# A change to a kernel

A Trainium2 kernel in Tile. Each change is traced through the code before it is run; then its result is given, and at the end why.

## The inputs

From the reference program:

~~~python
D_MODEL = 1024
BATCH = 1
SEQ = 256
DEPTH = 2
MIX_W = D_MODEL // 4
N_BRANCH = 4
CHUNK = 64
EPS = 1e-6
ROPE_BASE = 10000.0
CONV_K = 4
RET_HEADS = 4
RET_DK = MIX_W // RET_HEADS
RET_DV = MIX_W // RET_HEADS
SSD_HEADS = 4
SSD_P = MIX_W // SSD_HEADS
SSD_N = 128
SSD_GROUPS = 2
SSD_CONV_CH = MIX_W + 2 * SSD_GROUPS * SSD_N
GLA_HEADS = 4
GLA_DK = MIX_W // (2 * GLA_HEADS)
GLA_DV = MIX_W // GLA_HEADS
GLA_RANK = 16
GLA_TAU = 16.0
ML_HEADS = 4
ML_DK = MIX_W // ML_HEADS
ML_DV = MIX_W // ML_HEADS
D_FF = 2816
N_EXPERTS = 8
TOP_K = 2
EXPERT_FF = 2816
IN_SIZES = (
    MIX_W, MIX_W, MIX_W, MIX_W,
    MIX_W, SSD_CONV_CH, SSD_HEADS,
    GLA_HEADS * GLA_DK, GLA_HEADS * GLA_DK, MIX_W, MIX_W, GLA_RANK,
    2 * MIX_W, MIX_W, MIX_W, ML_HEADS, ML_HEADS,
    N_BRANCH * D_MODEL,
)
IN_COLS = sum(IN_SIZES)
Q_BLOCK = 128
NEG_INF = -1e30
MLA_HEADS = 8
QK_NOPE = 64
QK_ROPE = 32
V_HEAD = 64
Q_LORA = 256
KV_LORA = 128
ROPE_THETA = 10000.0
POOL_GROUPS = 4
def setup_inputs(seed=0):
    out = dict(first_inputs(seed))
    for name, value in second_inputs(seed + 1).items():
        if name != "x":
            out[name + "_2"] = value
    return out
def setup_inputs(seed=0):
    import zlib
    import numpy as np
    out = dict(_drawn_inputs(seed))
    spreads = {}
    factors = {'ret_norm_g': 4.864,
     'gla_norm_g': 2.789,
     'ml_conv_b': 3.07,
     'ml_b_i': 64.0,
     'ml_norm_g': 8.0,
     'g_cq_2': 5.71,
     'g_ckv_2': 3.471}
    for name, (base, spread) in spreads.items():
        noise = np.random.default_rng([zlib.crc32(name.encode()), seed]).standard_normal(out[name].shape)
        drawn = base * np.exp(spread * noise) if base else spread * noise
        out[name] = jnp.asarray(drawn.astype(out[name].dtype))
    for name, factor in factors.items():
        out[name] = (out[name] * factor).astype(out[name].dtype)
    return out
~~~

## The kernel

This version passes the check below. Parts that the changes do not touch are left out, as marked.

~~~python
from contextlib import ExitStack, contextmanager
import numpy as np
import concourse.bass as bass
import concourse.tile as tile
from concourse import mybir
F32 = mybir.dt.float32
F32R = mybir.dt.float32r
I32 = mybir.dt.int32
AF = mybir.ActivationFunctionType
ALU = mybir.AluOpType
AX = mybir.AxisListType
PSUM = bass.MemoryType.PSUM
D = 1024
S = 256
KD = D // 128
FF = 2816
NE = 8
EPS = 1e-6
NEG = -1e30
KH = 2
K2 = KH // 2
def const_tables():
# ... lines 23 to 33 left out
    ang = (t.astype(np.float32)[None, :] * np.tile(inv.astype(np.float32), 4)[:, None]).astype(np.float32)
# ... lines 35 to 59 left out
CBASE = ["U", "L", "ones", "before", "iota1"]
CONE = ["caus", "mneg", "qcos", "qsin", "kcos", "ksin", "gsub", "gblk", "hmask", "bmask"]
CTWO = ["mcos", "msin", "rcnt"]
def pack(parts):
    off, cols, n = {}, [], 0
    for name, a in parts:
        a = np.asarray(a)
        if a.shape[0] < 128:
            a = np.concatenate([a, np.zeros((128 - a.shape[0], a.shape[1]), a.dtype)], 0)
        off[name] = (n, a.shape[1])
        n += a.shape[1]
        cols.append(a)
    return np.ascontiguousarray(np.concatenate(cols, 1)), off
def fm(v):
    return np.ascontiguousarray(v.reshape(-1, 128).T)
def bc(v):
    return np.broadcast_to(v.reshape(1, -1), (128, v.size))
GAINS = [("mix_norm_g", 0), ("mix_norm_g", 1), ("ffn_norm_g", 0), ("ffn_norm_g", 1), ("final_norm_g", None),
# ... lines 78 to 100 left out
class Net:
    def __init__(self, ctx, tc, A, offs, stop=None):
        self.tc, self.nc, self.A, self.offs, self.stop = tc, tc.nc, A, offs, stop
        nc = tc.nc
        self.const = ctx.enter_context(tc.tile_pool(name="const", bufs=1))
        self.wp = ctx.enter_context(tc.tile_pool(name="wp", bufs=1))
        self.act = ctx.enter_context(tc.tile_pool(name="act", bufs=1))
        self.ps = ctx.enter_context(tc.tile_pool(name="ps", bufs=4, space=PSUM))
        lead = self.const.tile([128, A["lead"].shape[1]], F32, name="lead")
        self.x = [self.const.tile([128, D], F32, name=f"x{t}") for t in range(2)]
        self.xss = self.new_ss()
        self.cb = self.const.tile([128, A["cbase"].shape[1]], F32, name="cbase")
# ... lines 113 to 125 left out
        self.cone = self.const.tile([128, 1], F32, name="cone1")
        nc.vector.memset(self.cone, 1.0)
    def mm(self, name="mm"):
        return self.ps.tile([128, 512], F32, tag="mm", name=name)
    def sm(self, name="sm"):
        return self.ps.tile([128, 512], F32, tag="sm", name=name)
    def wload(self, src, width=512):
        nc = self.nc
        srcs = src if isinstance(src, list) else [src]
        k = srcs[0].shape[0] // 128
        n = sum(a.shape[1] for a in srcs)
        out = []
        with self.prio(WPRIO):
            raw = self.wp.tile([128, RAWCOLS], F32, tag="raw", name="raw", bufs=RAWBUFS)
            rv = raw[:, :k * n].rearrange("p (k c) -> p k c", k=k)
            c = 0
            for a in srcs:
                nc.sync.dma_start(rv[:, :, c:c + a.shape[1]], a.rearrange("(k p) c -> p k c", p=128))
                c += a.shape[1]
            for kk in range(k):
                row = []
                for c in range(0, n, width):
                    m = min(width, n - c)
                    hi = self.wp.tile([128, 512], F32R, tag="whi", name="whi", bufs=SPBUFS)
                    lo = self.wp.tile([128, 512], F32R, tag="wlo", name="wlo", bufs=SPBUFS)
                    self.split(hi[:, :m], lo[:, :m], rv[:, kk, c:c + m])
                    row.append((hi, lo))
                out.append(row)
        return out
    @contextmanager
    def prio(self, p):
        old = self.tc.cur_priority
        self.tc.cur_priority = p
        yield
        self.tc.cur_priority = old
    def mm3(self, out, a, b, start, stop):
        mm = self.nc.tensor.matmul
        mm(out, a[0], b[0], start=start, stop=False)
        mm(out, a[1], b[0], start=False, stop=False)
        mm(out, a[0], b[1], start=False, stop=stop)
    def split(self, hi, lo, src, scale=None):
        nc = self.nc
        if scale is None:
            nc.scalar.copy(hi, src)
            nc.vector.tensor_tensor(lo, src, hi.bitcast(F32), ALU.subtract)
        else:
            nc.scalar.activation(hi, src, AF.Copy, scale=scale)
            nc.vector.scalar_tensor_tensor(lo, src, scale, hi.bitcast(F32), ALU.mult, ALU.subtract)
    def rstd(self, ss, inv_n, pool, tag, mul=1.0):
        nc = self.nc
        n = ss.shape[-1]
        v, y, u, z = [pool.tile([128, n], F32, tag="rs" + tag + a, name="rs" + a, bufs=2) for a in "vyuz"]
# ... lines 178 to 190 left out
    def gain(self, src):
        g = self.T([128, D], "gain")
        with self.prio(CPRIO):
            self.nc.sync.dma_start(g, src.partition_broadcast(128))
        return g
    def sumsq(self, src, ss, junk):
        self.nc.scalar.activation(junk[:, :src.shape[-1]], src, AF.Square, accum_out=ss)
    def sq_half(self, src, ss, c, scale=1.0):
        junk = self.act.tile([128, 512], F32, tag="junk", name="junk", bufs=2)
        self.nc.scalar.activation(junk, src, AF.Square, scale=scale, accum_out=ss[:, c:c + 1])
    def new_ss(self):
        return [self.act.tile([128, 2], F32, tag=f"xss{t}", name="xss", bufs=2) for t in range(2)]
    def rstd_of(self, ss):
        s = self.act.tile([128, 1], F32, tag="nss", name="nss", bufs=2)
        self.tt(s, ss[:, 0:1], ss[:, 1:2], ALU.add)
        return self.rstd(s, 1.0 / D, self.act, "n")
    def norm_begin(self, g):
        self.ng = g
        self.nhT = [self.act.tile([128, KD, S], F32R, tag=f"hT{i}", name=f"hT{i}") for i in range(2)]
    def norm_tile(self, t):
        nc, hT, g = self.nc, self.nhT, self.ng
        ts = slice(t * 128, (t + 1) * 128)
        for q in range(0, KD, 4):
            p = self.sm("pT")
            for k in range(4):
                nc.tensor.transpose(p[:, k * 128:(k + 1) * 128], self.x[t][:, (q + k) * 128:(q + k + 1) * 128],
                                    self.ident)
            for k in range(4):
                self.split(hT[0][:, q + k, ts], hT[1][:, q + k, ts], p[:, k * 128:(k + 1) * 128],
                           g[:, q + k:q + k + 1])
    def norm_scale(self, rs=None, feat=True):
        nc = self.nc
        rr = self.act.tile([128, 4], F32, tag="rr", name="rr", bufs=2)
        if rs is None:
            s = self.act.tile([128, 2], F32, tag="nss2", name="nss2", bufs=2)
# ... lines 226 to 230 left out
        if feat:
            rb = self.act.tile([128, S], F32, tag="rb", name="rb", bufs=2)
            dg = self.act.tile([128, S], F32, tag="dg", name="dg")
# ... lines 234 to 242 left out
    def keep_t(self, out, p, t):
        self.nc.scalar.activation(out, p, AF.Copy, scale=self.r[t])
    def keep_f(self, out, p):
        n = p.shape[-1] // S
        rb = self.rb[:p.shape[0]]
        if n == 1:
            self.tt(out, p, rb, ALU.mult)
        else:
            self.tt(out.rearrange("p (a s) -> p a s", a=n), p.rearrange("p (a s) -> p a s", a=n),
                    rb.unsqueeze(1).to_broadcast([p.shape[0], n, S]), ALU.mult)
    def to_T(self, hT, h, t, n, scale=None):
        nc = self.nc
        for q in range(0, n, 4):
            m = min(4, n - q)
            p = self.sm("pT")
            for k in range(m):
                nc.tensor.transpose(p[:, k * 128:(k + 1) * 128], h[:, (q + k) * 128:(q + k + 1) * 128], self.ident)
            pv = p[:, :m * 128].rearrange("p (k i) -> p k i", k=m)
            self.split(hT[0][:, q:q + m, t * 128:(t + 1) * 128], hT[1][:, q:q + m, t * 128:(t + 1) * 128], pv,
                       scale)
    def tok(self, hT, k, t):
        return (hT[0][:, k, t * 128:(t + 1) * 128], hT[1][:, k, t * 128:(t + 1) * 128])
    def gemm(self, hT, src, parts, by_tile=False):
        nc = self.nc
        nK = src.shape[0] // 128
        outs = []
        for p in parts:
            if p[0] == "t":
                outs.append([self.mm(), self.mm()])
            else:
                outs.append(None)
        nf = sum(p[0] == "f" for p in parts)
        fb = self.fb = [self.mm() for _ in range((nf + 1) // 2)]
        j = 0
        for i, p in enumerate(parts):
            if p[0] == "f":
                outs[i] = fb[j // 2][:, (j % 2) * S:(j % 2 + 1) * S]
                j += 1
        if by_tile:
            ws = [self.wload(src[k0 * 128:(k0 + KH) * 128, :]) for k0 in range(0, nK, KH)]
            for t in range(2):
                for k in range(nK):
                    hi, lo = ws[k // KH][k % KH][0]
                    for p, o in zip(parts, outs):
                        cs = slice(p[1], p[1] + p[2])
                        self.mm3(o[t][:, :p[2]], self.tok(hT, k, t), (hi[:, cs], lo[:, cs]), k == 0, k == nK - 1)
            return outs
        for k0 in range(0, nK, KH):
            nk = min(KH, nK - k0)
            w = self.wload(src[k0 * 128:(k0 + nk) * 128, :])
            self.gemm_half(hT, w, k0, nk, nK, parts, outs)
        return outs
    def gemm_half(self, hT, w, k0, nk, nK, parts, outs):
        for kk in range(nk):
            k = k0 + kk
            hi, lo = w[kk][0]
            st, sp = k == 0, k == nK - 1
            jf = 0
            for p, o in zip(parts, outs):
                if p[0] == "t":
                    c0, n = p[1], p[2]
                    for t in range(2):
                        self.mm3(o[t][:, :n], self.tok(hT, k, t),
                                 (hi[:, c0:c0 + n], lo[:, c0:c0 + n]), st, sp)
                else:
                    self.mmf(o, p[1](hi), p[1](lo), hT, k, st and jf % 2 == 0, sp)
                    jf += 1
    def T(self, shape, tag, dt=F32, bufs=1):
        return self.mx.tile(shape, dt, tag=tag, name=tag, bufs=bufs)
    def slot(self, shape, name):
        return self.view(self.mx.tile([128, 512], F32, tag="slot", name=name, bufs=NSLOT), shape)
    def eslot(self, shape, name):
        return self.view(self.mx.tile([128, 512], F32, tag="eslot", name=name, bufs=NESLOT), shape)
    @staticmethod
    def view(t, shape):
        n = int(np.prod(shape[1:]))
        v = t[:shape[0], :n]
        if len(shape) == 3:
            return v.rearrange("p (a b) -> p a b", a=shape[1])
        if len(shape) == 4:
            return v.rearrange("p (a b c) -> p a b c", a=shape[1], b=shape[2])
        return v
    def P(self, name):
        o, w = self.offs[self.pp_name][name + str(self.layer)]
        return self.pp[:, o:o + w]
    def half(self, name):
        o, w = self.offs[self.pp_name][name + str(self.layer)]
        o -= self.offs[self.pp_name]["ssd_conv_b" + str(self.layer)][0]
        return self.convh[:, o:o + w]
    def tt(self, out, a, b, op):
        self.nc.vector.tensor_tensor(out, a, b, op)
    def silu2(self, out, src):
        self.nc.scalar.activation(out, src, AF.Tanh, scale=0.5)
        self.nc.vector.scalar_tensor_tensor(out, out, 1.0, src, ALU.add, ALU.mult)
    def log_sig_parts(self, z, tag, scale=1.0):
        nc = self.nc
        shp = list(z.shape)
        m0, e, ln = [self.T(shp, tag + n) for n in "mel"]
        nc.vector.tensor_scalar(m0, z, 0.0, scale, ALU.min, ALU.mult)
        nc.scalar.activation(e, z, AF.Abs)
        nc.scalar.activation(e, e, AF.Exp, scale=-1.0)
        nc.scalar.activation(ln, e, AF.Ln, bias=self.cone[:, 0:1])
        return m0, e, ln
    def conv_silu(self, src, w, b, taps, out):
        nc = self.nc
        acc = self.T([128, S], "cva", bufs=2)
        sg = self.T([128, S], "cvs", bufs=2)
        nc.scalar.activation(acc, src, AF.Identity, bias=b, scale=w[:, taps - 1:taps])
        for s in range(1, taps):
            nc.vector.scalar_tensor_tensor(acc[:, s:], src[:, :S - s], w[:, taps - 1 - s:taps - s],
                                           acc[:, s:], ALU.mult, ALU.add)
        nc.scalar.activation(sg, acc, AF.Tanh)
        nc.vector.scalar_tensor_tensor(out, sg, 1.0, acc, ALU.add, ALU.mult)
    def head_out(self, o, gate, g, tag, add=0.0):
        nc = self.nc
        sq = self.slot([128, 8, 64], "hsq")
        ss = self.T([128, 8], "hss", bufs=2)
        y = self.slot([128, 8, 64], "hy")
        o8 = o.rearrange("p (a d) -> p a d", d=64)
        nc.scalar.activation(sq, o8, AF.Square)
        nc.vector.tensor_reduce(ss, sq, AX.X, ALU.add)
        r = self.rstd(ss, 1.0 / 64, self.mx, "h", 0.5)
        self.tt(y, o8, r.unsqueeze(2).to_broadcast([128, 8, 64]), ALU.mult)
        yf = y.rearrange("p a d -> p (a d)")
        nc.vector.scalar_tensor_tensor(yf, gate, add, yf, ALU.add, ALU.mult)
        return self.br_T(y.rearrange("p (t a) d -> p t (a d)", t=2), g, 2, tag)
    def br_T(self, y, g, n, tag):
        nc = self.nc
        hl = [self.T([128, n, S], f"{tag}{i}", F32R) for i in range(2)]
        for q in range(0, n, 2):
            p = self.sm("pT")
            for k in range(2):
                for t in range(2):
                    nc.tensor.transpose(p[:, k * S + t * 128:k * S + t * 128 + 128],
                                        y[:, t, (q + k) * 128:(q + k + 1) * 128], self.ident)
            if g is None:
                pv = p.rearrange("p (k s) -> p k s", k=2)
                self.split(hl[0][:, q:q + 2, :], hl[1][:, q:q + 2, :], pv)
            else:
                for k in range(2):
                    self.split(hl[0][:, q + k, :], hl[1][:, q + k, :], p[:, k * S:(k + 1) * S],
                               g[:, q + k:q + k + 1])
        return hl
    def retention(self, qk, vg):
        nc, K = self.nc, self.K
# ... lines 388 to 447 left out
    def ssd(self, szp, xb, bcp, dt):
# ... lines 449 to 463 left out
        R = [self.slot([128, 4, 128], "sR") for _ in range(2)]
# ... lines 465 to 487 left out
        for blk in range(3):
# ... lines 489 to 494 left out
            G = self.slot([128, 2, 2, 128], "sG")
# ... lines 496 to 513 left out
        for t in range(2):
            self.sumsq(y[:, t], ss[:, t:t + 1], sm_[t])
        r = self.rstd(ss, 1.0 / 1024, self.mx, "s", 0.5)
        for t in range(2):
            nc.vector.tensor_scalar(y[:, t], y[:, t], r[:, t:t + 1], None, ALU.mult)
        return self.br_T(y, self.P("ssd_norm_g"), 2, "ys")
    def gla(self, qp, kp, vg, gap):
        nc, K, C = self.nc, self.K, self.C
# ... lines 522 to 533 left out
        m0, _, ln = self.log_sig_parts(p[:, :S], "gl", 1.0 / 16)
# ... lines 535 to 583 left out
        A = []
# ... lines 585 to 612 left out
    def mlstm(self, qkp, vo, lf, ip):
# ... lines 614 to 623 left out
        R = [self.slot([128, 4, 128], "mR") for _ in range(2)]
# ... lines 625 to 633 left out
        m = self.T([128, 2, 4], "mm_")
        mx = self.T([128, 3, 4], "mmx")
        nc.vector.tensor_copy(m.rearrange("p t h -> p (t h)"), pc[:, :8])
        mneg = K["mneg"].unsqueeze(1).to_broadcast([128, 4, 128])
        dms = []
        for blk in range(3):
# ... lines 640 to 645 left out
            else:
                nc.tensor.matmul(p, C["U"], R[blk // 2], start=True, stop=True)
                self.tt(dm, p.rearrange("p (h j) -> p h j", h=4), mneg, ALU.add)
            nc.vector.tensor_reduce(mx[:, blk], dm, AX.X, ALU.max)
            self.tt(m[:, (blk + 1) // 2], m[:, (blk + 1) // 2], mx[:, blk], ALU.max)
            dms.append(dm)
        nm = self.T([128, 2, 4], "mnm")
# ... lines 653 to 658 left out
        for t in range(2):
            nj = 128 * (t + 1)
            for par in range(2):
                p = self.sm()
                r0 = slice(64 * par, 64 * par + 64)
                for hh in range(2):
                    nc.tensor.matmul(p[:, hh * nj:hh * nj + nj], us[0][r0, hh, t * 128:t * 128 + 128], us[1][r0, hh, :nj],
                                     start=True, stop=True)
                pv = p[:, :2 * nj].rearrange("p (h j) -> p h j", h=2)
# ... lines 668 to 678 left out
        nc.scalar.activation(em, nm, AF.Exp)
        nc.vector.scalar_tensor_tensor(den, den, -1.0, den, ALU.mult, ALU.max)
        self.tt(den, den, em, ALU.max)
        nc.vector.reciprocal(den, den)
        sT = []
# ... lines 684 to 694 left out
        for h in range(4):
# ... lines 696 to 698 left out
            nc.tensor.matmul(o[:, os_], sT[2][:, h], v[1][:, hs], start=False, stop=True)
        hh = self.slot([128, 8, 64], "mh")
        self.tt(hh, o.rearrange("p (a d) -> p a d", d=64),
                den.rearrange("p t h -> p (t h)").unsqueeze(2).to_broadcast([128, 8, 64]), ALU.mult)
        return self.head_out(hh.rearrange("p a d -> p (a d)"), gate.rearrange("p t c -> p (t c)"),
                             self.P("ml_norm_g"), "ym", 1.0)
    def gates(self, wg):
        sig = []
        for c in range(2):
            o = self.gemm(self.hT, wg[:, c * 512:(c + 1) * 512], [("t", 0, 512)])[0]
            for t in range(2):
                g = self.T([128, 512], "gate", bufs=NGATE)
                self.nc.scalar.activation(g, o[t], AF.Tanh, scale=self.rh[t])
                sig.append(g)
        return sig
    def merge(self, sig, y, wbr, nk, merged, first, last):
        nc = self.nc
        ws = [self.wload(wbr[k0 * 128:(k0 + K2) * 128, :]) for k0 in range(0, nk, K2)]
        for t in range(2):
            for c in range(2):
                p = self.mm()
                for k in range(nk):
                    self.mm3(p, self.tok(y, k, t), ws[k // K2][k % K2][c], k == 0, k == nk - 1)
                g = sig[c * 2 + t]
                mt = merged[t][:, c * 512:(c + 1) * 512]
                if first:
                    nc.vector.scalar_tensor_tensor(mt, g, 1.0, p, ALU.add, ALU.mult)
                else:
                    nc.vector.scalar_tensor_tensor(g, g, 1.0, p, ALU.add, ALU.mult)
                    (nc.vector if last else nc.gpsimd).tensor_tensor(mt, mt, g, ALU.add)
# ... lines 729 to 732 left out
        def one(k, t, wt, cs=(0, 1)):
            for c in cs:
                self.mm3(ps[t][c], lhs(k, t), wt[0][c], k == 0, k == nK - 1)
        def row(k):
            return self.wload(w[k * 128:(k + 1) * 128, :])
# ... lines 738 to 752 left out
        def last(t, c):
            for k in range(tail, nK):
                one(k, t, ws[k - tail], (c,))
# ... lines 756 to 772 left out
    def adder(self, r=None):
        self.xss = self.new_ss()
        def done(t, c, p):
            xs = self.x[t][:, c * 512:(c + 1) * 512]
            if r is None:
                self.tt(xs, p, xs, ALU.add)
            else:
                self.nc.vector.scalar_tensor_tensor(xs, p, r[t], xs, ALU.mult, ALU.add)
            self.sq_half(xs, self.xss[t], c)
        return done
    def merged_out(self, merged, w, done, nxt, late):
        nc = self.nc
        mT = {}
        for t in range(2):
            for q in range(2):
                p = self.sm("pT")
                for k in range(4):
                    kk = q * 4 + k
                    nc.tensor.transpose(p[:, k * 128:(k + 1) * 128], merged[t][:, kk * 128:(kk + 1) * 128],
                                        self.ident)
                mT[t, q] = [self.eslot([128, 512], "mT").bitcast(F32R) for _ in range(2)]
                self.split(mT[t, q][0], mT[t, q][1], p, 0.5)
        ps = [[self.mm() for c in range(2)] for t in range(2)]
        def lhs(k, t):
            ks = slice(k % 4 * 128, k % 4 * 128 + 128)
            return mT[t, k // 4][0][:, ks], mT[t, k // 4][1][:, ks]
        self.accumulate(ps, lhs, w, done, nxt, late, HEAD)
    def mix1(self, l, nxt):
        nc, A = self.nc, self.A
        self.layer = l
        hT = self.hT
        W = A["w_in"][l]
        def blk(c0):
            return lambda w: w[:, c0:c0 + 128]
        self.load_consts(self.mx, CONE, "cone")
        self.convh = self.T([128, 50], "convh")
        o = self.offs["pone"][f"ssd_conv_b{l}"][0]
        nc.vector.tensor_scalar(self.convh, self.pp[:, o:o + 50], 0.5, None, ALU.mult)
        merged = [self.act.tile([128, D], F32, tag="h", name=f"mg{t}", bufs=2) for t in range(2)]
        y, sig = {}, {}
        def gates(n):
            sig[n] = self.gates(W[:, 3868 + n * 1024:3868 + (n + 1) * 1024])
        def merge(n, first=False):
            self.merge(sig[n], y[n], A["w_branch"][l, n], 2, merged, first, n == 0)
        gvg = self.gemm(hT, W[:, 2332:2844], [("t", 0, 512)], True)[0]
        gvgs = [self.eslot([128, 512], "gvgs") for _ in range(2)]
# ... lines 819 to 827 left out
        nc.scalar.copy(s12, p[:, :56].rearrange("p (t c) -> p t c", t=2))
        gq = self.T([128, S], "gq")
        gk = self.T([128, S], "gk")
        nc.vector.scalar_tensor_tensor(gq, o[1], 32.0 ** -0.5, self.rb, ALU.mult, ALU.mult)
        self.keep_f(gk, o[2])
        dt, lf, ip = self.small_logs([s12[:, t, 16:20] for t in range(2)], [s12[:, t, 20:28] for t in range(2)])
        y[2] = self.gla(gq, gk, gvgs, ga)
        self.gemm(hT, W[:, 2844:3356], [("f", blk(c)) for c in (0, 128, 256, 384)])
        mq = [self.eslot([128, 2, S], "mqr") for _ in range(2)]
        for i in range(2):
            self.keep_f(mq[i].rearrange("p a s -> p (a s)"), self.fb[i])
        ovo = self.gemm(hT, W[:, 3356:3868], [("t", 0, 512)])[0]
        vo = [self.eslot([128, 512], "mvo") for _ in range(2)]
        for t in range(2):
            self.keep_t(vo[t], ovo[t], t)
        y[3] = self.mlstm([mq[i // 2][:, i % 2] for i in range(4)], vo, lf, ip)
        gates(2)
        o = self.gemm(hT, W[:, 1024:1536], [("t", 0, 256), ("f", blk(256)), ("f", blk(384))])
# ... lines 846 to 869 left out
    def ffn(self, w1, w3, w2, done_of, nxt, late):
# ... lines 871 to 873 left out
        G = [self.T([128, FF // 128, S], f"G{i}", F32R) for i in range(2)]
# ... lines 875 to 887 left out
        for c0 in range(256, FF, 512):
            ps = [[self.mm(), self.sm()] for m in range(2)]
            for k0 in range(0, KD, KH):
                for m, w in enumerate((w1, w3)):
                    wt = self.wload(w[k0 * 128:(k0 + KH) * 128, c0:c0 + 512])
                    for kk in range(KH):
                        k = k0 + kk
                        hi, lo = wt[kk][0]
                        for b in range(4):
                            bs = slice(b * 128, b * 128 + 128)
# ... lines 898 to 906 left out
        py = [[self.mm() for c in range(2)] for t in range(2)]
        self.accumulate(py, lambda k, t: self.tok(G, k, t), w2, done_of(self.r), nxt, late)
    def mmf(self, o, wh, wl, hT, k, start, stop):
        mm = self.nc.tensor.matmul
        xh, xl = hT[0][:, k, :], hT[1][:, k, :]
        mm(o, wh, xh, start=start, stop=False, skip_group_check=True)
        mm(o, wl, xh, start=False, stop=False, skip_group_check=True)
        mm(o, wh, xl, start=False, stop=stop, skip_group_check=True)
    def ffn1(self, l, nxt):
        A = self.A
        self.ffn(A["ffn_w1"][0], A["ffn_w3"][0], A["ffn_w2"][0], self.adder, nxt, False)
    def swiglu(self, hT, w1, w3, w2, done):
        nc = self.nc
        G = [self.T([128, FF // 128, 128], f"G{i}", F32R, bufs=2) for i in range(2)]
        for c0 in range(0, FF, 512):
            n = min(512, FF - c0)
            ps = [self.mm() for m in range(2)]
            for k0 in range(0, KD, KH):
                for m, w in enumerate((w1, w3)):
                    wt = self.wload(w[k0 * 128:(k0 + KH) * 128, c0:c0 + n])
                    for kk in range(KH):
                        k = k0 + kk
                        hi, lo = wt[kk][0]
                        self.mm3(ps[m][:, :n], (hT[0][:, k], hT[1][:, k]), (hi[:, :n], lo[:, :n]),
                                 k == 0, k == KD - 1)
# ... lines 932 to 940 left out
        py = [[self.mm() for c in range(2)]]
        self.accumulate(py, lambda k, t: (G[0][:, k, :], G[1][:, k, :]), w2, done)
    def route(self, hT):
# ... lines 944 to 969 left out
        nc.vector.tensor_scalar(sel, sel, 1.5, None, ALU.is_lt)
        mx = self.T([128, 2], "lmx")
        nc.vector.tensor_reduce(mx, lg, AX.X, ALU.max)
        gate = self.T([128, 2, 8], "egate")
        self.tt(gate, lg, mx.unsqueeze(2).to_broadcast([128, 2, 8]), ALU.subtract)
        nc.scalar.activation(gate, gate, AF.Exp)
        self.tt(gate, gate, sel, ALU.mult)
        nc.vector.tensor_reduce(mx, gate, AX.X, ALU.add)
        nc.vector.reciprocal(mx, mx)
        self.tt(gate, gate, mx.unsqueeze(2).to_broadcast([128, 2, 8]), ALU.mult)
        p = self.sm()
        nc.tensor.matmul(p[:, 0:8], C["U"], sel[:, 0], start=True, stop=True)
# ... lines 982 to 987 left out
        cnt = self.T([128, 1], "cnt")
        nc.vector.tensor_reduce(cnt, p[:, 16:24], AX.X, ALU.max)
        ci = self.T([128, 1], "cnti", I32)
        nc.vector.tensor_copy(ci, cnt)
        return sel, gate, pos, ci
    def expert(self, e, base, hs, sel, gate, pos):
        nc, A = self.nc, self.A
        P = self.T([128, 2, 128], "oh", F32R, bufs=2)
        ps = pos
        if base:
            ps = self.T([128, 2, 8], "posb", bufs=2)
            nc.vector.tensor_scalar(ps, pos, -float(base), None, ALU.add)
        for t in range(2):
            nc.vector.tensor_scalar(P[:, t], self.C["iota1"], ps[:, t, e:e + 1], sel[:, t, e:e + 1],
                                    ALU.is_equal, ALU.mult)
        pP = self.sm("pT")
        for t in range(2):
            nc.tensor.transpose(pP[:, t * 128:t * 128 + 128], P[:, t].bitcast(F32), self.ident)
        PT = self.T([128, S], "ohT", F32R, bufs=2)
        nc.scalar.copy(PT, pP[:, :S])
        xg = self.T([128, D], "xg")
        for c in range(2):
            p = self.sm()
            cs = slice(c * 512, (c + 1) * 512)
            for t in range(2):
                for i in range(2):
                    nc.tensor.matmul(p, P[:, t], hs[t][i][:, cs], start=t + i == 0, stop=t + i == 2)
            nc.scalar.copy(xg[:, cs], p)
        gT = [self.T([128, KD, 128], f"xgT{i}", F32R) for i in range(2)]
        self.to_T(gT, xg, 0, KD)
        def done(_, c, py):
            yh = self.T([128, 512], "yeh", F32R)
            yl = self.T([128, 512], "yel", F32R)
            self.split(yh, yl, py)
            for t in range(2):
                p = self.sm()
                nc.tensor.matmul(p, PT[:, t * 128:t * 128 + 128], yh, start=True, stop=False)
                nc.tensor.matmul(p, PT[:, t * 128:t * 128 + 128], yl, start=False, stop=True)
                xs = self.x[t][:, c * 512:(c + 1) * 512]
                nc.vector.scalar_tensor_tensor(xs, p, gate[:, t, e:e + 1], xs, ALU.mult, ALU.add)
        self.swiglu(gT, A["moe_w1"][0, e], A["moe_w3"][0, e], A["moe_w2"][0, e], done)
    def moe(self, l):
# ... lines 1030 to 1033 left out
        for t in range(2):
            f = self.act.tile([128, D], F32, tag="h", name="h", bufs=2)
            h.append([self.T([128, D], f"hs{i}", F32R, bufs=2) for i in range(2)])
            nc.vector.scalar_tensor_tensor(f, self.x[t], self.r[t], g, ALU.mult, ALU.mult)
            self.split(h[t][0], h[t][1], f)
        for e in range(NE):
            self.expert(e, 0, h, sel, gate, pos)
        if OVERFLOW:
            with tc.If(nc.values_load(ci[0:1, 0:1], min_val=0, max_val=S) > CAP):
                for e in range(NE):
                    self.expert(e, 128, h, sel, gate, pos)
    def mla(self, cin, l):
        nc, A = self.nc, self.A
        K = self.K
        wq = [self.wload(A["w_uq"][l, k * 128:(k + 1) * 128, :], 384)[0] for k in range(2)]
        wkv = self.wload(A["w_ukv"][l])[0]
        cq = self.slot([128, 2, 256], "cq")
        ckv = self.slot([128, 2, 128], "ckv")
        ss = self.T([128, 4], "css")
        for t in range(2):
            self.sumsq(cin[t][:, :256], ss[:, t:t + 1], cq[:, t])
            self.sumsq(cin[t][:, 256:384], ss[:, 2 + t:3 + t], ckv[:, t])
        nc.vector.tensor_scalar(ss[:, 2:4], ss[:, 2:4], 2.0, None, ALU.mult)
        r = self.rstd(ss, 1.0 / 256, self.mx, "c")
        for t in range(2):
            nc.vector.tensor_scalar(cq[:, t], cin[t][:, :256], r[:, t:t + 1], None, ALU.mult)
            nc.vector.tensor_scalar(ckv[:, t], cin[t][:, 256:384], r[:, 2 + t:3 + t], None, ALU.mult)
        gq, gk = self.P("g_cq"), self.P("g_ckv")
        cqT = self.br_T(cq, gq, 2, "ycT")
        ckT = [self.T([128, S], f"ckT{i}", F32R) for i in range(2)]
        p = self.sm("pT")
        for t in range(2):
            nc.tensor.transpose(p[:, t * 128:t * 128 + 128], ckv[:, t], self.ident)
        self.split(ckT[0], ckT[1], p[:, :S], gk[:, 0:1])
        cos = K["mcos"].rearrange("p (t d) -> p t d", t=2)
        sin = K["msin"].rearrange("p (t d) -> p t d", t=2)
        def rope(dst, src, t, n):
            shp = [128, n, 16]
            c = cos[:, t].unsqueeze(1).to_broadcast(shp)
            s = sin[:, t].unsqueeze(1).to_broadcast(shp)
            w = self.T([128, 4, 4, 16], "rp", bufs=2)
            self.tt(w[:, 0, :n], src[:, :, 0:16], c, ALU.mult)
            self.tt(w[:, 1, :n], src[:, :, 16:32], s, ALU.mult)
            self.tt(w[:, 2, :n], src[:, :, 16:32], c, ALU.mult)
            self.tt(w[:, 3, :n], src[:, :, 0:16], s, ALU.mult)
            self.tt(dst[:, :, 0:16], w[:, 0, :n], w[:, 1, :n], ALU.subtract)
            self.tt(dst[:, :, 16:32], w[:, 2, :n], w[:, 3, :n], ALU.add)
        qT, kT, v = {}, {}, [self.slot([128, 8, 64], "mlv") for _ in range(2)]
        for t in range(2):
            kr = self.T([128, 1, 32], "krr", bufs=2)
            rope(kr, cin[t][:, 384:416].unsqueeze(1), t, 1)
            for hh in range(2):
                q = self.slot([128, 4, 96], "mq")
                kk = self.slot([128, 4, 96], "mk")
                p = self.sm()
                for k in range(2):
                    hi, lo = wq[k][hh]
                    self.mm3(p[:, :384], self.tok(cqT, k, t), (hi[:, :384], lo[:, :384]), k == 0, k == 1)
                nc.scalar.copy(q, p[:, :384].rearrange("p (h d) -> p h d", d=96))
                p = self.sm()
                tk = slice(t * 128, t * 128 + 128)
                self.mm3(p, (ckT[0][:, tk], ckT[1][:, tk]), wkv[hh], True, True)
                pv = p.rearrange("p (h d) -> p h d", d=128)
                nc.scalar.copy(kk[:, :, :64], pv[:, :, :64])
                nc.scalar.copy(v[t][:, 4 * hh:4 * hh + 4], pv[:, :, 64:])
                rope(q[:, :, 64:], q[:, :, 64:], t, 4)
                nc.gpsimd.tensor_copy(kk[:, :, 64:], kr.to_broadcast([128, 4, 32]))
                for dst, src in ((qT, q), (kT, kk)):
                    p = self.sm("pT")
                    for h in range(4):
                        nc.tensor.transpose(p[:96, h * 128:h * 128 + 128], src[:, h], self.ident)
                    d = dst[t, hh] = self.slot([96, 4, 128], "mT")
                    nc.scalar.copy(d, p[:96].rearrange("p (h i) -> p h i", h=4))
        scale = 96.0 ** -0.5
        mx = self.T([128, 2, 8], "smx")
        sums = self.T([128, 2, 8], "ssum")
        pT = {}
        for t in range(2):
            nj = 128 * (t + 1)
            per = 512 // nj
            for h0 in range(0, 8, per):
                p = self.sm()
                pv = p.rearrange("p (h j) -> p h j", h=per)
                for h in range(per):
                    for jt in range(t + 1):
                        hd = h0 + h
                        nc.tensor.matmul(pv[:, h, jt * 128:jt * 128 + 128], qT[t, hd // 4][:, hd % 4],
                                         kT[jt, hd // 4][:, hd % 4], start=True, stop=jt < t)
                    nc.tensor.matmul(pv[:, h, nj - 128:], self.mrow[:, 0:128], self.mrow[:, 128:256],
                                     start=False, stop=True)
                nc.vector.tensor_reduce(mx[:, t, h0:h0 + per], pv, AX.X, ALU.max)
                nc.vector.tensor_scalar(mx[:, t, h0:h0 + per], mx[:, t, h0:h0 + per], -scale, None, ALU.mult)
                pr = self.slot([128, 512], "prob")
                for h in range(per):
                    hd = h0 + h
                    nc.scalar.activation(pr[:, h * nj:h * nj + nj], pv[:, h], AF.Exp, bias=mx[:, t, hd:hd + 1],
                                         scale=scale, accum_out=sums[:, t, hd:hd + 1])
                pp = self.sm("pT")
                for a in range(4):
                    nc.tensor.transpose(pp[:, a * 128:a * 128 + 128], pr[:, a * 128:a * 128 + 128], self.ident)
                ppT = self.slot([128, 4, 128], "ppT")
                nc.scalar.copy(ppT.rearrange("p a i -> p (a i)"), pp)
                for a in range(4):
                    pT[t, h0 + a * 128 // nj, (a * 128 % nj) // 128] = ppT[:, a]
        nc.vector.reciprocal(sums, sums)
        yl = []
        for t in range(2):
            y = self.slot([128, 8, 64], "ya")
            o = self.sm("mlo")
            for h in range(8):
                for jt in range(t + 1):
                    nc.tensor.matmul(o[:, h * 64:h * 64 + 64], pT[t, h, jt], v[jt][:, h], start=jt == 0, stop=jt == t)
            self.tt(y, o.rearrange("p (h d) -> p h d", h=8), sums[:, t].unsqueeze(2).to_broadcast([128, 8, 64]),
                    ALU.mult)
            yl.append(y)
        yT = [self.T([128, 4, S], f"yaT{i}", F32R) for i in range(2)]
        for t in range(2):
            self.to_T(yT, yl[t].rearrange("p h d -> p (h d)"), t, 4)
        return yT
    def pool(self, z):
        nc, K = self.nc, self.K
        W = 16 + S
        acc = self.slot([128, 2, S], "zacc")
        zs = []
        for b in range(2):
            zp = self.slot([128, W], "zp")
            nc.vector.memset(zp[:, :16], 0.0)
            self.tt(zp[:, 16:], z[:, b], self.rb, ALU.mult)
            zs.append(zp)
        for b in range(2):
            lvl = zs[b]
            n = 2 if b == 0 else 4
            for i in range(n):
                w = 1 << i
                nx = self.slot([128, W], "zl")
                nc.vector.memset(nx[:, :16], 0.0)
                self.tt(nx[:, 16:], lvl[:, 16:], lvl[:, 16 - w:W - w], ALU.add)
                lvl = nx
                if i == n - 2:
                    nc.vector.tensor_copy(acc[:64, b], nx[:64, 16:])
                if i == n - 1:
                    nc.vector.tensor_copy(acc[64:, b], nx[64:, 16:])
        self.tt(acc, acc, K["rcnt"].rearrange("p (b s) -> p b s", b=2), ALU.mult)
        for b in range(2):
            self.tt(acc[:, b], acc[:, b], zs[b][:, 16:], ALU.subtract)
        bd = self.T([128, 2, 128], "pbd")
        nc.vector.memset(bd, 0.0)
        pw = self.P("pool_w").rearrange("p (b d) -> p b d", b=2)
        nc.vector.tensor_copy(bd[:64, :, :64], pw[:64])
        nc.vector.tensor_copy(bd[64:, :, 64:], pw[64:])
        y = [self.T([128, 2, S], f"yb{i}", F32R) for i in range(2)]
        p = self.sm()
        for b in range(2):
            nc.tensor.matmul(p[:, b * S:b * S + S], bd[:, b], acc[:, b], start=True, stop=True)
        for b in range(2):
            self.split(y[0][:, b], y[1][:, b], p[:, b * S:b * S + S], self.P("pool_scale")[:, b:b + 1])
        return y
    def sgu(self, u, v):
# ... lines 1192 to 1194 left out
        for t in range(2):
            self.sumsq(v[:, t], ss[:, t:t + 1], vn[:, t])
        r = self.rstd(ss, 1.0 / 256, self.mx, "g")
        for t in range(2):
            nc.vector.scalar_tensor_tensor(vn[:, t], v[:, t], r[:, t:t + 1], self.P("g_sgu"), ALU.mult, ALU.mult)
# ... lines 1200 to 1208 left out
        for t in range(2):
            for g in range(4):
                gs = slice(g * 64, g * 64 + 64)
                nc.vector.scalar_tensor_tensor(y[:, t, gs], p[:, t * 256 + g * 64:t * 256 + g * 64 + 64],
                                               self.P("sgu_b")[:, g:g + 1], u[:, t, gs], ALU.add, ALU.mult)
        return self.br_T(y, None, 2, "ycT")
    def convb(self, b, c, x):
        nc = self.nc
        z = self.slot([128, 2, S], "cz")
        acc = self.slot([128, 2, S], "cacc")
        self.tt(z, c, x, ALU.mult)
        w = self.P("conv_w").rearrange("p (b k) -> p b k", k=3)
        y = [self.T([128, 2, S], f"yd{i}", F32R) for i in range(2)]
        for i in range(2):
            nc.vector.tensor_scalar(acc[:, i], z[:, i], w[:, i, 2:3], None, ALU.mult)
            for s in (1, 2):
                nc.vector.scalar_tensor_tensor(acc[:, i, s:], z[:, i, :S - s], w[:, i, 2 - s:3 - s], acc[:, i, s:],
                                               ALU.mult, ALU.add)
        self.tt(acc, acc, b, ALU.mult)
        self.split(y[0], y[1], acc)
        return y
    def post_norm(self, g, last=False, r=None):
        nc = self.nc
        f = [self.act.tile([128, D], F32, tag="h", name=f"pn{t}", bufs=2) for t in range(2)]
# ... lines 1233 to 1251 left out
                        self.sq_half(xs, self.xss[t], c)
        return done
    def mix2(self, l, nxt):
        nc, A = self.nc, self.A
        self.layer = l
        hT = self.hT
        W = A["w_in_2"][l]
        def blk(c0):
            return lambda w: w[:, c0:c0 + 128]
        merged = [self.act.tile([128, D], F32, tag="h", name=f"mg{t}", bufs=2) for t in range(2)]
        y = {}
        br = {0: ("w_br_a", 4), 1: ("w_br_b", 2), 2: ("w_br_c", 2), 3: ("w_br_d", 2)}
        sig = {}
        def gates(n):
            sig[n] = self.gates(W[:, 1952 + n * 1024:1952 + (n + 1) * 1024])
        def merge(n, first=False):
            w, nk = br[n]
            self.merge(sig[n], y[n], A[w][l], nk, merged, first, n == 0)
        o = self.gemm(hT, W[:, 0:416], [("t", 0, 416)], True)[0]
        cin = [self.eslot([128, 416], "cin") for _ in range(2)]
        for t in range(2):
            self.keep_t(cin[t], o[t][:, :416], t)
        o = self.gemm(hT, W[:, 416:928], [("t", 256, 256), ("f", blk(0)), ("f", blk(128))])
        su = self.eslot([128, 2, 256], "su")
        sv = self.eslot([128, 2, 256], "sv")
        for t in range(2):
            self.keep_t(su[:, t], o[0][t][:, :256], t)
        y[1] = self.pool(self.fb[0].rearrange("p (b s) -> p b s", b=2))
        o = self.gemm(hT, W[:, 928:1440], [("t", 0, 256), ("f", blk(256)), ("f", blk(384))])
        for t in range(2):
            self.keep_t(sv[:, t], o[0][t][:, :256], t)
        cb = self.eslot([128, 2, S], "cvb")
        self.keep_f(cb.rearrange("p b s -> p (b s)"), self.fb[0])
        y[2] = self.sgu(su, sv)
        self.gemm(hT, W[:, 1440:1952], [("f", blk(c)) for c in (0, 128, 256, 384)])
        cc = self.eslot([128, 2, S], "cvc")
        self.keep_f(cc.rearrange("p b s -> p (b s)"), self.fb[0])
        rb2 = self.rb.unsqueeze(1).to_broadcast([128, 2, S])
        nc.gpsimd.tensor_tensor(cc, cc, rb2, ALU.mult)
        y[3] = self.convb(cb, cc, self.fb[1].rearrange("p (b s) -> p b s", b=2))
        y[0] = self.mla(cin, l)
        for n in (1, 2, 3, 0):
            gates(n)
            merge(n, n == 1)
        self.merged_out(merged, A["w_out_2"][l], self.post_norm(self.gain(A["g_post_mix"][l])), nxt, True)
    def ffn2(self, l, nxt):
        A = self.A
        g = self.gain(A["g_post_ffn"][l])
        self.ffn(A["w_ffn_gate"][l], A["w_ffn_up"][l], A["w_ffn_down"][l],
                 lambda r: self.post_norm(g, nxt is None and self.stop is None, r), nxt, True)
    def load_consts(self, pool, names, key):
        t = pool.tile([128, self.A[key].shape[1]], F32, name=key)
        self.nc.sync.dma_start(t, self.A[key])
        self.K = {n: t[:, self.offs[key][n][0]:sum(self.offs[key][n])] for n in names}
    def load_params(self, pool, key):
        self.pp = pool.tile([128, self.A[key].shape[1]], F32, name=key)
        self.nc.sync.dma_start(self.pp, self.A[key])
        self.pp_name = key
    def phase(self, name, f, *a):
        with self.tc.tile_pool(name=name, bufs=1) as self.mx:
            f(*a)
        return self.stop == name
    def finish(self):
        for t in range(2):
            self.nc.sync.dma_start(self.A["out"][t * 128:(t + 1) * 128, :], self.x[t])
    def first(self):
        tc, nc = self.tc, self.nc
        with tc.tile_pool(name="one", bufs=1) as pool:
            self.load_params(pool, "pone")
            L = self.L
            if self.phase("mix1_0", self.mix1, 0, L["ffn_norm_g0"]) or self.phase("ffn1_0", self.ffn1, 0,
                                                                                L["mix_norm_g1"]):
                return True
            if self.phase("mix1_1", self.mix1, 1, L["ffn_norm_g1"]) or self.phase("moe", self.moe, 1):
                return True
        return False
# ... lines 1328 to 1356 left out
    def second(self):
        with self.tc.tile_pool(name="two", bufs=1) as pool:
            self.load_params(pool, "ptwo")
            self.load_consts(pool, CTWO, "ctwo")
            self.mrow = pool.tile([1, 256], F32, name="mrow")
# ... lines 1362 to 1364 left out
            L = self.L
# ... lines 1366 to 1378 left out
                return self.finish()
            if self.phase("final", self.final_norm):
                return self.finish()
        self.second()
        if self.stop is not None:
            self.finish()
OVERFLOW = True
CAP = 128
RAWCOLS = 512 * KH
NSLOT = 12
NESLOT = 8
NGATE = 4
NPD = 4
RAWBUFS = 8
SPBUFS = 8
WPRIO = 5
XPRIO = -100000
CPRIO = -1
TAIL = 3
LATE = 4
HEAD = 3
_W = ["w_in", "w_branch", "w_out", "ffn_w1", "ffn_w3", "ffn_w2", "moe_w1", "moe_w3", "moe_w2", "mix_norm_g",
      "ffn_norm_g", "final_norm_g"]
# ... lines 1402 to 1426 left out
def build(tc, aps, offs, names, stop=None, only2=False):
    with ExitStack() as ctx:
        A = {k: aps[k] for k in ("lead", "cbase", "cone", "ctwo", "pone", "ptwo", "x", "out")}
        A.update({k: aps[v] for k, v in names.items()})
        net = Net(ctx, tc, A, offs, stop)
        net.only2 = only2
        net.run()
def kernel(**inputs):
# ... lines 1435 to 1439 left out
    for n, a in arr.items():
        feed[f"in_{n}"] = a
        aps[n] = nc.dram_tensor(f"in_{n}", a.shape, mybir.dt.from_np(a.dtype), kind="ExternalInput").ap()
    aps["out"] = nc.dram_tensor("out_x", (S, D), F32, kind="ExternalOutput").ap()
# ... lines 1444 to 1448 left out
~~~

## The check

Each version is built for the chip and then run in the instruction-level simulator with its race detector on. The run must end, and the outputs must be finite and agree with the reference within bounds. A version can fail by a data race, a semaphore race, a deadlock, NaN or inf, wrong values, a read of memory that it has not written, or a refusal by the build. The simulator fills memory that was never written with NaN and refuses most reads of bytes that still belong to an earlier tile. Tile gives a tile its slot at its first write; tiles of one tag take their slots in the order in which the code first writes them, while other ready work may be reordered; a deadlock over slots is found when the kernel is built. The race detector takes semaphore waits and drains, with what follows from them, as order. Queue order serves between TensorE's matmuls and transposes, except in the row-tile case below; on another engine it does not order a compute instruction's write after an earlier compute instruction's read, whatever the distance. It also counts as data races, when nothing orders them, two engines on one PSUM bank and 32-partition quadrant, reads included; two matmuls from different row tiles of one tiling mode into one bank and quadrant; and two Pool instructions in which different Q7 cores both read or both write the same 16 partitions, the cores being counted from each operand's start partition. A wait on an engine's compute instruction covers its earlier compute instructions. Most reads of SBUF or PSUM bytes last written under another tensor's name are refused, padding included.

## Change 1, to the kernel above

~~~diff
--- before.py
+++ after.py
@@ -310,7 +310,9 @@
     def T(self, shape, tag, dt=F32, bufs=1):
         return self.mx.tile(shape, dt, tag=tag, name=tag, bufs=bufs)
     def slot(self, shape, name):
-        return self.view(self.mx.tile([128, 512], F32, tag="slot", name=name, bufs=NSLOT), shape)
+        return self.view(self.mx.tile([128, 512], F32, tag="slot", name=name, bufs=self.nslot), shape)
+    def mslot(self, shape, name):
+        return self.view(self.mx.tile([128, 512], F32, tag="mslot", name=name, bufs=NMSLOT), shape)
     def eslot(self, shape, name):
         return self.view(self.mx.tile([128, 512], F32, tag="eslot", name=name, bufs=NESLOT), shape)
     @staticmethod
@@ -804,6 +806,7 @@
         W = A["w_in"][l]
         def blk(c0):
             return lambda w: w[:, c0:c0 + 128]
+        self.nslot = NSLOT
         self.load_consts(self.mx, CONE, "cone")
         self.convh = self.T([128, 50], "convh")
         o = self.offs["pone"][f"ssd_conv_b{l}"][0]
@@ -1047,8 +1050,8 @@
         K = self.K
         wq = [self.wload(A["w_uq"][l, k * 128:(k + 1) * 128, :], 384)[0] for k in range(2)]
         wkv = self.wload(A["w_ukv"][l])[0]
-        cq = self.slot([128, 2, 256], "cq")
-        ckv = self.slot([128, 2, 128], "ckv")
+        cq = self.mslot([128, 2, 256], "cq")
+        ckv = self.mslot([128, 2, 128], "ckv")
         ss = self.T([128, 4], "css")
         for t in range(2):
             self.sumsq(cin[t][:, :256], ss[:, t:t + 1], cq[:, t])
@@ -1078,13 +1081,13 @@
             self.tt(w[:, 3, :n], src[:, :, 0:16], s, ALU.mult)
             self.tt(dst[:, :, 0:16], w[:, 0, :n], w[:, 1, :n], ALU.subtract)
             self.tt(dst[:, :, 16:32], w[:, 2, :n], w[:, 3, :n], ALU.add)
-        qT, kT, v = {}, {}, [self.slot([128, 8, 64], "mlv") for _ in range(2)]
+        qT, kT, v = {}, {}, [self.mslot([128, 8, 64], "mlv") for _ in range(2)]
         for t in range(2):
             kr = self.T([128, 1, 32], "krr", bufs=2)
             rope(kr, cin[t][:, 384:416].unsqueeze(1), t, 1)
             for hh in range(2):
-                q = self.slot([128, 4, 96], "mq")
-                kk = self.slot([128, 4, 96], "mk")
+                q = self.mslot([128, 4, 96], "mq")
+                kk = self.mslot([128, 4, 96], "mk")
                 p = self.sm()
                 for k in range(2):
                     hi, lo = wq[k][hh]
@@ -1102,7 +1105,7 @@
                     p = self.sm("pT")
                     for h in range(4):
                         nc.tensor.transpose(p[:96, h * 128:h * 128 + 128], src[:, h], self.ident)
-                    d = dst[t, hh] = self.slot([96, 4, 128], "mT")
+                    d = dst[t, hh] = self.mslot([96, 4, 128], "mT")
                     nc.scalar.copy(d, p[:96].rearrange("p (h i) -> p h i", h=4))
         scale = 96.0 ** -0.5
         mx = self.T([128, 2, 8], "smx")
@@ -1123,7 +1126,7 @@
                                      start=False, stop=True)
                 nc.vector.tensor_reduce(mx[:, t, h0:h0 + per], pv, AX.X, ALU.max)
                 nc.vector.tensor_scalar(mx[:, t, h0:h0 + per], mx[:, t, h0:h0 + per], -scale, None, ALU.mult)
-                pr = self.slot([128, 512], "prob")
+                pr = self.mslot([128, 512], "prob")
                 for h in range(per):
                     hd = h0 + h
                     nc.scalar.activation(pr[:, h * nj:h * nj + nj], pv[:, h], AF.Exp, bias=mx[:, t, hd:hd + 1],
@@ -1131,14 +1134,14 @@
                 pp = self.sm("pT")
                 for a in range(4):
                     nc.tensor.transpose(pp[:, a * 128:a * 128 + 128], pr[:, a * 128:a * 128 + 128], self.ident)
-                ppT = self.slot([128, 4, 128], "ppT")
+                ppT = self.mslot([128, 4, 128], "ppT")
                 nc.scalar.copy(ppT.rearrange("p a i -> p (a i)"), pp)
                 for a in range(4):
                     pT[t, h0 + a * 128 // nj, (a * 128 % nj) // 128] = ppT[:, a]
         nc.vector.reciprocal(sums, sums)
         yl = []
         for t in range(2):
-            y = self.slot([128, 8, 64], "ya")
+            y = self.mslot([128, 8, 64], "ya")
             o = self.sm("mlo")
             for h in range(8):
                 for jt in range(t + 1):
@@ -1260,6 +1263,7 @@
             return lambda w: w[:, c0:c0 + 128]
         merged = [self.act.tile([128, D], F32, tag="h", name=f"mg{t}", bufs=2) for t in range(2)]
         y = {}
+        self.nslot = NSLOT2
         br = {0: ("w_br_a", 4), 1: ("w_br_b", 2), 2: ("w_br_c", 2), 3: ("w_br_d", 2)}
         sig = {}
         def gates(n):
@@ -1277,6 +1281,7 @@
         for t in range(2):
             self.keep_t(su[:, t], o[0][t][:, :256], t)
         y[1] = self.pool(self.fb[0].rearrange("p (b s) -> p b s", b=2))
+        y[0] = self.mla(cin, l)
         o = self.gemm(hT, W[:, 928:1440], [("t", 0, 256), ("f", blk(256)), ("f", blk(384))])
         for t in range(2):
             self.keep_t(sv[:, t], o[0][t][:, :256], t)
@@ -1289,7 +1294,6 @@
         rb2 = self.rb.unsqueeze(1).to_broadcast([128, 2, S])
         nc.gpsimd.tensor_tensor(cc, cc, rb2, ALU.mult)
         y[3] = self.convb(cb, cc, self.fb[1].rearrange("p (b s) -> p b s", b=2))
-        y[0] = self.mla(cin, l)
         for n in (1, 2, 3, 0):
             gates(n)
             merge(n, n == 1)
@@ -1387,6 +1391,8 @@
 RAWCOLS = 512 * KH
 NSLOT = 12
 NESLOT = 8
+NSLOT2 = 6
+NMSLOT = 10
 NGATE = 4
 NPD = 4
 RAWBUFS = 8
~~~

### Trace

Step 1. The hunks in order.
- `slot`: `bufs` becomes `self.nslot`. New `mslot`: tag "mslot", [128, 512] fp32, `bufs=NMSLOT`, in the phase pool `self.mx`.
- `mix1`: `self.nslot = NSLOT` (12).
- `mla`: `cq`, `ckv` move to "mslot".
- `mla`: the two `v` tiles, and `q`, `kk`, move to "mslot".
- `mla`: the transposed tiles `d` ("mT", stored in `qT`, `kT`) move to "mslot".
- `mla`: `pr` moves to "mslot".
- `mla`: `ppT` and `y` move to "mslot".
- `mix2`: `self.nslot = NSLOT2` (6).
- `mix2`: `y[0] = self.mla(cin, l)` is called after `pool`, before the third `gemm`.
- `mix2`: the old call after `convb` is removed.
- Constants: `NSLOT2 = 6`, `NMSLOT = 10`.

Step 2. Is `self.nslot` set before every `slot` call? `mix1` sets it ahead of `load_consts`, `mix2` ahead of its first `gemm`, and `first` runs `mix1_0` as the first phase. The attribute persists into later phases. Bodies of `ffn`, `moe`, `final_norm` and `run` are partly left out; the printed parts raise no call before the assignment.

Step 3. Space. Each tile is 512 × 4 = 2048 bytes per partition. In the `mix2` pool, "slot" was 12 × 2 KiB = 24 KiB; now 6 × 2 + 10 × 2 = 32 KiB, a growth of 8 KiB. The total cannot be formed, since `__init__`, `second` and `sgu` are partly left out. A refusal for space stays possible and is not shown.

Step 4. Do ten "mslot" slots serve the projection loop? A tile takes its slot at first write and frees it after its last reader. The first writes come in code order.
- `cq`, `ckv`: written by `sumsq`, read last by the transposes in `br_T` and into `ckT`. Both free before the loop needs them.
- t=0, hh=0: `nc.scalar.copy(q, ...)`, `nc.scalar.copy(kk[:, :, :64], ...)`, `nc.scalar.copy(v[t][:, 4*hh:4*hh+4], ...)`, then `qT[0,0]`, then `kT[0,0]`. `q` frees after its four transposes, `kk` after its four. Kept: v0, qT00, kT00 = 3.
- t=0, hh=1: kept v0, qT00, kT00, qT01, kT01 = 5.
- t=1, hh=0: q, kk, v1, qT10, kT10 are written. Kept at the end, counting no early frees: 5 + 3 = 8.
- t=1, hh=1: q makes 9, kk makes 10. The transposes of q write PSUM `p = self.sm("pT")` and need no "mslot". q then frees, and qT11 takes that slot (10). The transposes of kk go to another "sm" tile, kk frees, and kT11 takes its slot (10).

The loop closes with exactly ten live tiles: v0, v1, four qT, four kT. No request in it waits on a later write.

Step 5. The attention loop at t=0: nj = 128, per = 4, h0 in {0, 4}. The first new tile is `pr`, the eleventh. Which tile frees without a later "mslot" write? The score matmuls read `qT[t, hd // 4]` and `kT[jt, hd // 4]` into PSUM.
- h0=0: matmuls read qT00 and kT00. qT00 has no other reader, so it frees: 9. `pr` takes it: 10.
- h0=4: its matmuls need only an "sm" tile, and the tag has 4 slots (`bufs=4`), with at most the scores of h0=0 and `pp` in use. They read qT01, which frees: 9.
- `pr` frees after the four transposes into `pp`; `ppT` A is written. Then `pr` again, freed, and `ppT` B.

kT00 and kT01 are read again at t=1 with jt=0, so they stay. After t=0: v0, v1, qT10, qT11, four kT, ppT A, ppT B = 10.

Step 6. Can ppT A and B free early? Their readers are `nc.tensor.matmul(o[:, h*64:...], pT[t, h, jt], v[jt][:, h], ...)` with `o = self.sm("mlo")`. In the code `o` is first written after all score tiles and `pp` tiles of t=1, all of tag "sm". Tiles of one tag are first written in code order, so `o` for t=0 cannot be written before the `pp` of t=1, h0=6. A and B stay, and so do v0 and v1, until the whole attention loop is through.

Step 7. t=1: nj = 256, per = 2, h0 in {0, 2, 4, 6}. Ten are live, and `pr` of h0=0 needs a slot. hd // 4 = 0 for h0 = 0 and 2, so qT10, kT00, kT10 free only after the matmuls of h0=2. The "sm" order is S0, pp0, S2, pp2, S4, pp4, S6, pp6.
- S2's first write follows pp0's first write, by tag order.
- pp0's first write is `nc.tensor.transpose(pp[...], pr[...], self.ident)`, which reads `pr` of h0=0.
- `pr` of h0=0 is first written by the Exp activation, which needs an "mslot".
- The matmuls of S0 free nothing: qT10, kT00, kT10 are read again in S2; qT11, kT01, kT11 in S4 and S6.

The suspicion: is any of the ten free before pp0? By the list above and step 6, none is. The chain pr0 → slot → S2 matmuls → pp0 → pr0 is closed.

Step 8. Correction to step 5. The same tag order holds at t=0: the scores of h0=4 follow `pp` of h0=0. This does no harm there. qT00 frees for `pr`, `pr` frees after `pp` is written, and `ppT` A takes that slot (10). Then S4 frees qT01 for `pr`, whose slot passes to B. The count entering t=1 is still 10.

Step 9. Check against the passing constant of 12. Entering t=1 with 10: pr0 11, ppT 11 after pr0 frees; S2 frees three: 8; pr, ppT: 9; S4: pr 10, ppT 10; S6 frees three: 7, then 8; two `y` tiles: at most 10. The peak is 12 only if measured at S2's eve as 11 plus overlap; strictly 11 slots suffice. That fits a pass at 12 and a stall at 10.

Step 10. "slot" at 6 in `pool`. Write order: zp0, zp1, then for b=0 nx0, `acc` (at i = n−2 = 0), nx1: 5 live. nx0 frees after nx1 is written, nx1 after its copy to `acc[64:, b]`. For b=1: zp0, zp1, acc are kept (3), and each level needs the previous one plus itself: 5. Six is enough. `convb` holds z and acc only. `sgu` is partly left out.

Step 11. The moved call. `mla` reads `cin`, written by `keep_t` after the first `gemm`, still ahead of it, and `self.K`, `self.mrow` from `second`. Weights: each `wq` entry has n = 768 at width 384, 2 pairs, so 4; `wkv` gives 2 pairs at width 512 if its width is 1024 (hh = 0, 1). Six of the 8 `SPBUFS`, consumed inside the projection loop without need of later loads. "eslot" frees `cin` sooner than before. The tags "ycT0", "ycT1" have one slot: `cqT` now comes first and frees after the q projections, then `sgu` writes y[2] there. No cycle arises. `self.fb` is reassigned by the next `gemm` before its use.

Step 12. Weighing. The slot cycle of step 7 follows from printed lines and the per-tag write order, on every schedule, and is found when the kernel is built, before any simulated race or value. The 8 KiB growth could bring a space refusal, which is possible only and ranks second. The forecast is a deadlock over "mslot" at the first `pr` of t=1.

Verdict before the run: it deadlocks (chance of passing: 7 in 100).

### Result

The version deadlocked.

~~~text
DeadlockException: Deadlock detected!
Tile prob_29239 (needed by I-29240, InstActivation from kernel.py::1132) is waiting for a slot of tag 'mslot' of pool 'mix2_0' (bufs=10); all of that tag's slots are held by mT_29058, mT_29096, mT_29135, mT_29142, mT_29173, mT_29180, mlv_29012, mlv_29013, ppT_29205, ppT_29228.
Tile whi_30235 (needed by I-30237, InstTensorCopy from kernel.py::169) is waiting for a slot of tag 'whi' (without tag= or offset=, a tile's tag is its name) of pool 'wp' (bufs=8); all of that tag's slots are held by whi_30133, whi_30137, whi_30143, whi_30147, whi_30191, whi_30195, whi_30213, whi_30217.
Tile raw_30433 (needed by I-30434, InstDMACopy from kernel.py::143) is waiting for a slot of tag 'raw' (without tag= or offset=, a tile's tag is its name) of pool 'wp' (bufs=8); all of that tag's slots are held by raw_30233, raw_30255, raw_30283, raw_30305, raw_30327, raw_30349, raw_30375, raw_30385.
If the tiles on a line above must be live at the same time, raise bufs= for their tag or give some of them another tag.
  line 1450, in kernel: with tile.TileContext(nc, schedule_with_timeline_sim=True) as tc:
~~~

## Trying a fix

Steps 7 and 9 found this fault. `prob_29239` is `pr` at t=1, h0=0. The ten 'mslot' holders are six `mT` (qT10, qT11, four kT), two `mlv` and `ppT` A and B. `NMSLOT = 10` lacks the eleventh; the 'whi' and 'raw' lines likely follow from that stall.

~~~diff
--- before.py
+++ after.py
@@ -1393,5 +1393,5 @@
 NESLOT = 8
 NSLOT2 = 6
-NMSLOT = 10
+NMSLOT = 11
 NGATE = 4
 NPD = 4
~~~

With eleven slots `pr` starts, `pp` reads it, and `ppT` inherits its slot. The h0=2 scores can then follow and free three tiles; the later live counts reach at most ten, both `y` included. The split tags and the early `mla` stay. The main risk is space: 2 KiB more, so `mix2` holds 10 KiB more than the kernel above. The slot use of `sgu`, partly left out, could also hide a second fault at `NSLOT2 = 6`. Chance of passing: 80 in 100.

The patched version passed the check.

The run confirms that eleven "mslot" slots clear the stall, that the space total still builds and that "slot" at 6 hides no second fault; the patched version was not run on a chip. The patch cures the fault for the check. It keeps the split tags and the early `mla`, adds no order, and gives up 2 KiB per partition. The forecast's doubt about `sgu` rested on left-out lines.

## Why change 1 failed

The rule is in the check's description: a tile takes its slot at its first write, and tiles of one tag are first written in code order. A cycle over "mslot" can therefore close through the write order of the PSUM tag "sm". Before the change the same attention lines ran under `NSLOT = 12`, one slot above the peak need of 11.

On a chip. The build stops while the instructions are being ordered, so no program exists and nothing reaches a chip.

The trace in hindsight. Step 7 decided it, on the count of ten from steps 4 and 8.

Step 5 was false in "its matmuls need only an "sm" tile": the h0=4 scores also follow `pp` of h0=0, so `qT[0, 1]` frees only afterwards. Step 8 corrected this.

The patched version bears out step 9's 11 slots. It also settles the space doubt of step 3: 6 + 11 slots, 34 KiB, build. Steps 2, 3 and 10 rested partly on left-out lines, and the pass shows no fault in them. Step 11's "No cycle arises" for "ycT" holds too, with `cqT` ahead of `sgu`.

To carry over. When tiles move to another tag or a tag's `bufs` shrinks, count the live tiles at each first write through every trip of the loop. For each holder, check whether its last reader sits behind the waiting tile, through the data or through the write order of a tag, such as the PSUM tag "sm".
